# A change to a kernel

A Trainium2 kernel in Tile for eight cores. Each change is traced through the code before it is run; then its result is given, and at the end why.

## The inputs

From the reference program:

~~~python
D_MODEL = 1024
BATCH = 1
SEQ = 1024
DEPTH = 1
CHUNK = 64
D_MIX = D_MODEL
D_POOL = D_MIX // 2
POOL_WINDOWS = (2, 4, 8, 16)
N_POOL_GROUPS = len(POOL_WINDOWS)
POOL_GROUP = D_POOL // N_POOL_GROUPS
D_SGU = D_MIX - D_POOL
SGU_HEADS = 4
SGU_HEAD_DIM = D_SGU // SGU_HEADS
SGU_BLOCK = 128
D_IN = D_POOL + 2 * D_SGU
PEER_HEADS = 8
N_KEYS = 128
N_EXPERTS = N_KEYS * N_KEYS
PEER_TOPK = 16
D_QUERY = 256
D_HALF = D_QUERY // 2
PEER_TOKEN_BLOCK = 128
EPS = 1e-6
kernel_name = "hybrid_pool_sgu_peer_block"
_drawn_inputs = setup_float32
def setup_float32(seed: int = 0) -> dict:
    key = jax.random.key(0)
    ks = jax.random.split(key, 16)
    f32 = jnp.float32
    L, D = DEPTH, D_MODEL
    x = jax.random.normal(ks[0], (BATCH, SEQ, D), f32)
    norm1_g = 1.0 + 0.02 * jax.random.normal(ks[1], (L, D), f32)
    w_in = jax.random.normal(ks[2], (L, D, D_IN), f32) * D ** -0.5
    pool_w = jax.random.normal(ks[3], (L, N_POOL_GROUPS, POOL_GROUP, POOL_GROUP), f32) * POOL_GROUP ** -0.5
    pool_scale = 1.0 + 0.02 * jax.random.normal(ks[4], (L, D_POOL), f32)
    sgu_norm_g = 1.0 + 0.02 * jax.random.normal(ks[5], (L, D_SGU), f32)
    sgu_w = jax.random.normal(ks[6], (L, SGU_HEADS, SGU_BLOCK, SGU_BLOCK), f32) * SGU_BLOCK ** -0.5
    sgu_b = 1.0 + 0.02 * jax.random.normal(ks[7], (L, SGU_HEADS, SGU_BLOCK), f32)
    w_out = jax.random.normal(ks[8], (L, D_MIX, D), f32) * D_MIX ** -0.5
    norm2_g = 1.0 + 0.02 * jax.random.normal(ks[9], (L, D), f32)
    peer_wq = jax.random.normal(ks[10], (L, D, PEER_HEADS * D_QUERY), f32) * D ** -0.5
    peer_keys = jax.random.normal(ks[11], (L, 2, PEER_HEADS, N_KEYS, D_HALF), f32) * D_HALF ** -0.5
    peer_u = jax.random.normal(ks[12], (L, N_EXPERTS, D), f32) * D ** -0.5
    peer_v = jax.random.normal(ks[13], (L, N_EXPERTS, D), f32) * PEER_HEADS ** -0.5
    final_g = 1.0 + 0.02 * jax.random.normal(ks[14], (D,), f32)
    return {"x": x, "norm1_g": norm1_g, "w_in": w_in, "pool_w": pool_w,
            "pool_scale": pool_scale, "sgu_norm_g": sgu_norm_g, "sgu_w": sgu_w,
            "sgu_b": sgu_b, "w_out": w_out, "norm2_g": norm2_g, "peer_wq": peer_wq,
            "peer_keys": peer_keys, "peer_u": peer_u, "peer_v": peer_v,
            "final_g": final_g}
def setup_float32(seed=0):
    import zlib
    import numpy as np
    out = dict(_drawn_inputs(seed))
    spreads = {}
    factors = {'pool_scale': 11.663,
     'sgu_norm_g': 17.765,
     'sgu_b': 16.108,
     'norm2_g': 9.971,
     'final_g': 8.182}
    for name, (base, spread) in spreads.items():
        noise = np.random.default_rng([zlib.crc32(name.encode()), seed]).standard_normal(out[name].shape)
        drawn = base * np.exp(spread * noise) if base else spread * noise
        out[name] = __import__('jax').numpy.asarray(drawn.astype(out[name].dtype))
    for name, factor in factors.items():
        out[name] = (out[name] * factor).astype(out[name].dtype)
    return out
def setup_inputs():
    return {k: jnp.asarray(v).astype(jnp.bfloat16) for k, v in setup_float32(0).items()}
~~~

## The kernel

This version passes the check below. Parts that the changes do not touch are left out, as marked.

~~~python
from contextlib import ExitStack
import numpy as np
import ml_dtypes
import concourse.bass as bass
import concourse.tile as tile
from concourse import mybir
P = 128
ALL = [list(range(8))]
AF = mybir.ActivationFunctionType
OP = mybir.AluOpType
AX = mybir.AxisListType
F32 = mybir.dt.float32
BF = mybir.dt.bfloat16
I32 = mybir.dt.int32
NEG = -3.0e38
WINDOWS = (2, 4, 8, 16)
def input_shard_spec():
    c = ("core_a", "core_b", "hbm")
    return {"peer_wq": (None, None, c), "peer_keys": (None, None, c, None, None)}
def _bands():
    main = np.zeros((8, P, 4, P), np.float32)
    halo = np.zeros((8, 16, 4, 16), np.float32)
    for c in range(8):
        for g, w in enumerate(WINDOWS):
            for t in range(P):
                pos = c * P + t
                n = min(pos + 1, w)
                for s in range(t - n + 1, t + 1):
                    if s >= 0:
# ... lines 30 to 35 left out
def kernel(tc: tile.TileContext, ins: dict, outs: list) -> None:
# ... lines 37 to 46 left out
    iota_i_d = nc.inline_tensor(np.tile(np.arange(P, dtype=np.int32), (P, 1)), name="iotai_c")
    TB, GT = 16, 32
    NS = 40
    ND = P - NS
    T2 = 0
    NU = ND - T2
    DD, XO = NU, NU - 64
    HN = ND - 80
    UB = 12
    iota_e_d = nc.inline_tensor(
        np.tile(np.repeat(np.arange(P, dtype=np.float32), TB), (P, 1)).astype(b16), name="iotae_c")
# ... lines 58 to 66 left out
    ):
# ... lines 68 to 70 left out
        def at(off, shape, dt, name):
            return mem.tile(shape, dt, name=name, offset=off)
        def in_(region, shape, dt, name):
            n = int(np.prod(shape[1:])) * sizes[dt]
            off = cursor[region]
            cursor[region] = off + (n + 31) // 32 * 32
            assert cursor[region] <= limit[region], (region, name)
            return mem.tile(shape, dt, name=name, offset=off)
# ... lines 79 to 83 left out
        def load_w_in(c, k, n, eng=nc.sync):
            eng.dma_start(out=w_in_s[:, c, k:k + n, :], in_=w_in_v[:, c, k:k + n, :])
# ... lines 86 to 128 left out
        EARLY = 4
# ... lines 130 to 135 left out
        def rstd_of(ms, rows, nm, lo=0, eps=1e-6):
            r = in_("G", [P, 1], F32, nm + "_r")
            nc.gpsimd.tensor_scalar(r[lo:lo + rows, :], ms, eps, None, OP.add)
            nc.gpsimd.tensor_tensor(r[lo:lo + rows, :], r[lo:lo + rows, :], mhalf[lo:lo + rows, :], OP.pow)
            return r[lo:lo + rows, :]
        def keep_warm(n):
            for _ in range(n):
                pw = pp.tile([P, 512], F32, name="pw", tag="g")
                nc.tensor.matmul(pw[:], warm[:, 0:P], warm[:], start=True, stop=True)
# ... lines 145 to 149 left out
        pt = pp.tile([P, 1024], BF, name="pt", tag="tr")
# ... lines 151 to 163 left out
        pt = pp.tile([P, 1024], BF, name="pt", tag="tr")
# ... lines 165 to 170 left out
        pt = pp.tile([P, 1024], BF, name="pt", tag="tr")
# ... lines 172 to 177 left out
        pa = pp.tile([P, 512], F32, name="pa", tag="a")
        pv = pp.tile([P, 512], F32, name="pv", tag="b")
        ph = pp.tile([P, 512], F32, name="ph", tag="b")
        pu = pp.tile([P, 512], F32, name="pu", tag="a")
# ... lines 182 to 187 left out
        pt = pp.tile([P, 1024], BF, name="pt", tag="tr")
# ... lines 189 to 202 left out
        pg = pp.tile([P, 512], F32, name="pg", tag="g")
# ... lines 204 to 212 left out
        nc.scalar.activation(a_s[:], pa[:], AF.Copy, scale=r1)
        nc.vector.tensor_scalar(ah_s[:], ph[:], r1h[:], None, OP.mult)
        ug = in_("E1", [P, 512], BF, "ug")
        nc.scalar.activation(ug[:], pu[:], AF.Gelu_apprx_tanh, scale=r1)
        abT = in_("E1", [P, 8, P], BF, "abT")
        pd = pp.tile([P, 512], F32, name="pd", tag="a")
# ... lines 219 to 224 left out
        dT = in_("E1", [P, 512], BF, "dT")
        nc.scalar.copy(dT[:], pd[:])
        py = pp.tile([P, 512], F32, name="py", tag="b")
        for g in range(4):
# ... lines 229 to 233 left out
        uT = pp.tile([P, 1024], BF, name="pt", tag="tr")
# ... lines 235 to 239 left out
        ph0 = pp.tile([P, 512], F32, name="ph0", tag="a")
        ph1 = pp.tile([P, 512], F32, name="ph1", tag="b")
        for n, phn in enumerate((ph0, ph1)):
# ... lines 243 to 248 left out
            if n == 0:
                ms2 = in_("E1", [P, 1], F32, "ms2")
                nc.vector.tensor_scalar(ms2[:], ss2[:, 0:1], 1e-6, None, OP.add)
        r2 = rstd_of(ss2[:, 1:2], P, "n2", eps=ms2[:])
        xb = in_("E1", [P, 1024], BF, "xb")
        xbT = at(104 * 1024, [P, 8, P], BF, "xbT")
        pts = [pp.tile([P, 1024], BF, name="pt", tag=tag) for tag in ("tr", "tr", "g")]
        nc.vector.tensor_scalar(xb[:, 0:512], h_s[:, 0:512], r2, None, OP.mult)
        nc.scalar.activation(xb[:, 512:1024], ph1[:], AF.Copy, scale=r2)
        for pt, ks in ((pts[0], (0, 1, 2)), (pts[1], (5, 6, 7)), (pts[2], (3, 4))):
# ... lines 259 to 267 left out
        xall = at(65536, [P, 8, 8, P], BF, "xall")
        Gsb = [at((96 + 8 * c) * 1024, [P, 8, 16, GT], BF, f"Gs{c}") for c in range(2)]
        Gr = [at((80 + 8 * c) * 1024, [P, 8, 16, GT], BF, f"Gr{c}") for c in range(2)]
        fin = in_("L1", [P, 1024], BF, "fin")
# ... lines 272 to 275 left out
        v_v = v_tab.rearrange("(c i p) d -> c p i d", c=8, p=P)[bass.ds(pid, 1)].rearrange("c p i d -> (c p) i d")
        iota_e = in_("L1", [P, P, TB], BF, "iota_e")
        keysT = in_("G", [P, 2, P], BF, "keysT")
        pt = pp.tile([P, 1024], BF, name="pt", tag="tr")
# ... lines 280 to 283 left out
        for p in range(2):
            pt = pp.tile([P, 1024], BF, name="pt", tag="tr")
            for k in range(8):
                nc.tensor.transpose(pt[:, k * P:(k + 1) * P], wq_s[:, k, p * P:(p + 1) * P], ident[:])
            eng = nc.scalar.copy if p else nc.vector.tensor_copy
            eng(wqT[:, p].rearrange("p k d -> p (k d)"), pt[:])
        wk = at(100 * 1024, [P, 8, 256], BF, "wk")
        for k2 in range(4):
            pk = pp.tile([P, 2, 256], F32, name="pk", tag="a" if k2 % 2 else "b")
            for k in range(2):
                for p in range(2):
                    nc.tensor.matmul(pk[:, k, p * P:(p + 1) * P], wqT[:, p, k2 * 2 + k, :], keysT[:, p, :],
                                     start=True, stop=True)
            eng = nc.scalar.copy if k2 % 2 else nc.vector.tensor_copy
            eng(wk[:, k2 * 2:k2 * 2 + 2, :], pk[:])
        uT_s = at(32 * 1024, [P, 8, 2048], BF, "uT_s")
        def u_transpose(i):
            pt = pp.tile([P, 1024], BF, name="pt", tag="tr")
            for k in range(8):
                nc.tensor.transpose(pt[:, k * P:(k + 1) * P], u_h[i // 8][:, i % 8, k * P:(k + 1) * P], ident[:])
            eng = nc.scalar.copy if i % 3 else nc.vector.tensor_copy
            eng(uT_s[:, :, i * P:(i + 1) * P], pt[:].rearrange("p (k e) -> p k e", e=P))
        for i in range(2):
# ... lines 307 to 317 left out
        def after_exchange(dst):
            nc.gpsimd.tensor_copy(dst, xall[0:1, 0:dst.shape[1], 0, 0:2])
# ... lines 320 to 334 left out
        for q4 in range(4):
            for i in range(2 + q4, min(EARLY, 3 + q4)):
                u_transpose(i)
            pq = pp.tile([P, 512], F32, name="pq", tag="a" if q4 % 2 else "b")
# ... lines 339 to 354 left out
        nc.vector.tensor_scalar(ii[:, :, 0, :], t16[:, :, 0, :].bitcast(I32), 127, 7,
                                OP.bitwise_and, OP.logical_shift_left)
        nc.vector.tensor_scalar(ii[:, :, 1, :], t16[:, :, 1, :].bitcast(I32), 127, None, OP.bitwise_and)
        mx = in_("L1", [P, 8], F32, "mx")
        nc.vector.scalar_tensor_tensor(mx[:], t16[:, :, 0, 0], 1.0, t16[:, :, 1, 0], OP.add, OP.add)
# ... lines 360 to 385 left out
        nc.vector.tensor_scalar(ij[:, 0, :], bb, 7, 127, OP.logical_shift_right, OP.bitwise_and)
        nc.vector.tensor_scalar(ij[:, 1, :], bb, 127, None, OP.bitwise_and)
        nc.vector.tensor_copy(lists[:, 0:2, :], ij[:])
        eg = in_("L1", [P, 8, 16], F32, "eg")
# ... lines 390 to 396 left out
        for lo, hi, sem in ((0, 2, 1), (2, 3, 4)):
            pt = pp.tile([P, 1024], BF, name="pt", tag="tr")
# ... lines 399 to 406 left out
        PZ = {}
        def u_block(b):
            i, hf = b // 2, b % 2
            pz = PZ[b] = pp.tile([P, 512], F32, name="pz", tag="a" if hf else "b")
            for k in range(8):
                nc.tensor.matmul(pz[:, 0:4 * NU], uT_s[:, k, i * P:(i + 1) * P],
                                 xall[:, hf * 4:hf * 4 + 4, k, 0:NU], start=k == 0, stop=k == 7)
        def u_act(b):
            i, hf = b // 2, b % 2
            nc.scalar.activation(act_h[i // 8][:, i % 8, hf * 4:hf * 4 + 4, :],
                                 PZ[b][:, 0:4 * NU].rearrange("p (r t) -> p r t", t=NU), AF.Gelu_apprx_tanh)
# ... lines 418 to 422 left out
        tasks, where = [], {}
        def task(name, eng, cost, deps=(), prio=0.0, fn=None, dma=None, need=None):
            tasks.append((prio, len(tasks), name, eng, cost, tuple(deps), fn, dma, need))
            where[name] = eng
        fin_at, clk = {}, dict(PE=0.0, DVE=0.0, ACT=0.0, POOL=0.0, SP=0.0)
        dma_busy = []
        def dma_end(ready, dur):
            for lo, hi in sorted(dma_busy):
                if ready + dur <= lo:
                    break
                ready = max(ready, hi)
            dma_busy.append((ready, ready + dur))
            return ready + dur
        U1 = 4 * NU * 8 * 0.000515
        VS = (32 - UB) * U1 + 6.0
        ST = 9.2
        NG = NS + T2
        ORDER = list(range(NG))
        TGT = {n: 3.0 + k * (VS + 5.5 * ST - 16.0) / NG for k, n in enumerate(ORDER)}
# ... lines 442 to 445 left out
        ysp = pp.tile([P, 8, 64], F32, name="ysp", tag="tr")
# ... lines 447 to 451 left out
        TMP = (184, 186, 188)
        slots = {"u": [(off, 0.0) for off in (14, 174, 176, 178, 184, 186)], "v": [(off, 0.0) for off in (28, 30, 164, 166, 182, 188)]}
        row, retired = {}, set()
        def take(kind, n):
            slots[kind].sort(key=lambda a: a[1])
            off = slots[kind].pop(0)[0]
            row[kind, n] = (at(off * 1024, [P, 1024], BF, f"{kind}r{n}"), off)
            return row[kind, n][0]
        def release(kind, n, when):
            off = row[kind, n][1]
            if off in TMP and when > VS - 14.0:
                retired.add(off)
            else:
                slots[kind].append((off, when))
        def slot_time(kind):
            def need():
                return min((w for _, w in slots[kind]), default=None)
            return need
        def retire_idle():
            for kind in slots:
                for s in list(slots[kind]):
                    if s[0] in TMP:
                        slots[kind].remove(s)
                        retired.add(s[0])
        def tmp_free():
            return 0.0 if len(retired) == 3 else None
        def fetch_x(k):
            if k < NG:
                n = ORDER[k]
                nc.sync.dma_start(out=xq[k % 4][:].rearrange("(q r) d -> q r d", r=32)[:, 0, :],
                                  in_=xs_d[n + XO:n + XO + 1, :].to_broadcast([4, 1024]))
        def gather(kind, n, tab):
            def fn():
                nc.gpsimd.indirect_dma_start(take(kind, n)[:], None, tab,
                                             bass.IndirectOffsetOnAxis(idx[:, n:n + 1], 0))
            return fn
        by_dve = set()
        def spread(k):
            if k < NG:
                nc.vector.stream_shuffle(xr[k % 2][:].bitcast(F32), xq[k % 4][:].bitcast(F32), [0] * 32)
                fetch_x(k + 4)
        def product(k, n):
            def fn():
                ug, x_n = row["u", n][0], xr[k % 2]
                spread(k + 1)
                if clk["ACT"] > clk["DVE"] + 2.5:
                    by_dve.add(n)
                    nc.vector.scalar_tensor_tensor(ug[:], ug[:], 1.0, x_n[:], OP.mult, OP.mult,
                                                   accum_out=dots[:, n:n + 1])
                    return 1.85
                nc.vector.tensor_tensor(ug[:], ug[:], x_n[:], OP.mult)
            return fn
        def total(n):
            def fn():
                e, ug = slice(n, n + 1), row["u", n][0]
                if n not in by_dve:
                    nc.scalar.activation(ug[:], ug[:], AF.Copy, accum_out=dots[:, e])
                nc.scalar.activation(act_s[:, e], dots[:, e], AF.Gelu_apprx_tanh)
                return 0.15 if n in by_dve else 1.2
            return fn
        def weight(n):
            def fn():
                nc.vector.tensor_tensor(coef[:, n:n + 1], act_s[:, n:n + 1], lT[:, 2, DD + n:DD + n + 1], OP.mult)
            return fn
        def combine(n):
            def fn():
                vr, c = row["v", n][0], n - T2
                for k in range(8):
                    nc.tensor.matmul(ysp[:, k, c:c + 1], vr[:, k * P:(k + 1) * P], coef[:, n:n + 1],
                                     start=True, stop=True)
            return fn
        def make_idx():
            nc.vector.scalar_tensor_tensor(idx[:], lT[:, 0, DD:P], 128.0, lT[:, 1, DD:P], OP.mult, OP.add)
            for k in range(4):
                nc.vector.tensor_copy(xq[k][0:1, 0:2], lT[0:1, 0, 0:2])
                fetch_x(k)
        fin_at["gl"], where["gl"] = 1.7, "SP"
        task("idx", "DVE", 0.4, (), -9.0, make_idx)
        task("x0", "DVE", 0.61, ("idx", "h00"), 1.5, lambda: spread(0))
        for k, n in enumerate(ORDER):
            tg = TGT[n]
            task(f"gu{n}", "POOL", 0.96, ("idx",), tg - 5.0, gather("u", n, u_tab), (0.65, 0.8, 1.5),
                 slot_time("u"))
            prev = (f"tk{ORDER[k - 1]}",) if k else ("x0",)
            task(f"tk{n}", "DVE", 1.23, (f"gu{n}",) + prev, tg, product(k, n))
            task(f"ac{n}", "ACT", 1.2, (f"tk{n}",), tg, total(n))
            task(f"cf{n}", "DVE", 0.07, (f"ac{n}", "gl"), -5.0, weight(n))
            if n >= T2:
                task(f"gv{n}", "POOL", 0.96, ("idx",), tg + 0.5, gather("v", n, v_tab), (0.65, 0.8, 1.5),
                     slot_time("v"))
                task(f"d{n}", "PE", 0.205, (f"cf{n}", f"gv{n}"), 50.0, combine(n))
        def load(dst, src):
            def fn():
                nc.sync.dma_start(out=dst, in_=src)
            return fn
        for k, (nm, dst, src, dur) in enumerate(
                [(f"lv{i}", v_s[:, i:i + 2, :], v_v[:, i:i + 2, :], 1.59) for i in (10, 12, 14)]
                + [("lsel", sel[:].rearrange("p a b -> p (a b)"), sel_d[:, :], 0.8),
                   ("lfg", fg[:], ins["final_g"][:].unsqueeze(0).to_broadcast([P, 1024]), 0.8)]):
            task(nm, "SP", 0.4, (f"tk{ORDER[k + 1]}",), 0.0, load(dst, src), (0.9, dur, 1.5))
        for b in range(UB, 32):
            deps = [f"U{b - 1}"] if b > UB else []
            if b - 4 >= UB:
                deps.append(f"A{b - 4}")
            task(f"U{b}", "PE", U1, deps, 1000.0 + b, lambda b=b: u_block(b))
            task(f"A{b}", "ACT", 0.38, (f"U{b}",), -8.0, lambda b=b: u_act(b))
        AB, Gs, PG = {}, {}, {}
        gfree = [0.0, 0.0]
        def g_time():
            return min(gfree) if gfree else None
        def g_time2():
            return max(gfree) if len(gfree) == 2 else None
        def g_pop():
            gfree.remove(min(gfree))
        def hots(g, part):
            def fn():
                if part == 0:
                    base = 144 if g == 1 else 152
                    AB[g] = (at(base * 1024, [P, P, TB], BF, f"A{g}"),
                             at((base + 4) * 1024, [P, P, TB], BF, f"B{g}"))
                m = min(TB, ND - g * TB)
                src = lT[:, part, g * TB:g * TB + m].unsqueeze(1).to_broadcast([P, P, m])
                if part < 2:
                    nc.vector.tensor_tensor(AB[g][part][:, :, 0:m], iota_e[:, :, 0:m], src, OP.is_equal)
                else:
                    A = AB[g][0]
                    nc.vector.tensor_tensor(A[:, :, 0:m], A[:, :, 0:m], src, OP.mult)
            return fn
        def sums(g, q):
            def fn():
                A, B = AB[g]
                c, o = g // 2, g % 2 * TB
                if o == 0 and q == 0:
                    Gs[c] = Gsb[c] if c < 2 else at(96 * 1024, [P, 8, 16, TB + HN], BF, "Gs2")
                g_pop()
                PG[g, q] = pp.tile([P, 4, P], F32, name="pgm", tag="g")
                for t in range(4):
                    nc.tensor.matmul(PG[g, q][:, t, :], B[:, :, q * 4 + t], A[:, :, q * 4 + t],
                                     start=True, stop=True)
            return fn
        def sums_out(g, q):
            def fn():
                o = g % 2 * TB + q * 4
                nc.scalar.copy(Gs[g // 2][:].rearrange("p s i t -> p (s i) t")[:, :, o:o + 4],
                               PG[g, q][:].rearrange("p t f -> p f t"))
                gfree.append(clk["ACT"] + 1.0)
            return fn
        QS = (4,) * 5 + (HN // 4,)
        G_AT = (3.0, 6.5, 14.0, 21.0, VS + 8.0, VS + 18.0)
        user = {}
        for g in range(6):
            buf = 144 if g == 1 else 152
            wait = [f"so{user[buf]},{q}" for q in range(4)] if buf in user else []
            user[buf] = g
            cost = 0.07 + 1.07 * min(TB, ND - g * TB) / TB
            task(f"h{g}0", "DVE", cost, wait, G_AT[g], hots(g, 0))
            task(f"h{g}1", "DVE", cost, [f"h{g}0"], G_AT[g] + 0.1, hots(g, 1))
            task(f"h{g}2", "DVE", cost, [f"h{g}1", "gl"], G_AT[g] + 0.2, hots(g, 2))
            for q in range(QS[g]):
                deps = [f"h{g}2", f"h{g}1"] + ([f"s{g},{q - 1}"] if q else [])
                if g in (4, 5):
                    deps.append("send0")
                task(f"s{g},{q}", "PE", 0.266, deps, 10.0 + g, sums(g, q), None, g_time)
                task(f"so{g},{q}", "ACT", 0.48, [f"s{g},{q}"], -3.0, sums_out(g, q))
        block = {"cc": cc, "sems": sems}
        def send_gates(c):
            def fn():
                ccn, sem = block["cc"], block["sems"][(2, 3, 0)[c]]
                inc = ccn.remote_dma_broadcast_einops(
                    Gr[c][:].rearrange("p r i t -> p r (i t)"), Gs[c][:].rearrange("p s i t -> p s (i t)"),
                    remote_sem=sem, rearrange="R p S f -> S p R f")
                ccn.wait_inc(sem, inc, acquire=[Gr[c][:]])
            return fn
        for c in range(3):
            deps = [f"so{g},{q}" for g in (2 * c, 2 * c + 1) for q in range(QS[g])]
            if c == 2:
                deps.append("swap")
            task(f"send{c}", "POOL", 0.06, deps, -6.0, send_gates(c), (0.9, 2.92 if c < 2 else 2.2, 0.5))
        late = {}
        def swap():
            cc_stack.close()
            Gr.append(at(32 * 1024, [P, 8, 16, TB + HN], BF, "Gr2"))
            late["Yr"] = [at((48 + 2 * s) * 1024, [P, 1024], BF, f"Yr{s}") for s in range(4)]
            late["Yr"].append(at(56 * 1024, [P, 8, 8 * HN], BF, "Yr4"))
            late["Yr5"] = [at(58 * 1024 + c.start * 2, [P, c.stop - c.start], BF, f"Yr5{n}") for n, c in enumerate(CUT)]
            late["fall"] = at(64 * 1024, [P, 8, 1024], BF, "fall")
            block["cc"] = cc_stack.enter_context(tc.collective(
                replica_groups=ALL, sems=14,
                shared_outs=[late["fall"][:], Gr[2][:]] + [y[:] for y in late["Yr"] + late["Yr5"]]))
            block["sems"] = list(block["cc"].sems)
            retire_idle()
            now = clk["POOL"]
            slots["u"] += [(off, now) for off in (40, 42, 44)]
            slots["v"] += [(46, now)]
        task("swap", "POOL", 0.3, ["A31", "send0", "send1"], -7.0, swap)
        W, Y, YS = {}, {}, {}
        FIRST = (0, 16, 32, 48, 80, 64)
        CUT = (slice(0, 512), slice(512, 768), slice(768, 1024))
        def weigh(s, n):
            def fn():
                m = HN if s == 4 else 16
                if n == 0:
                    W[s] = at((144 + 4 * (s % 2)) * 1024, [P, 16, 8, m], BF, f"W{s}")
                c, o = FIRST[s] // GT, FIRST[s] % GT
                isl = slice(n * 8, (n + 1) * 8)
                nc.vector.tensor_tensor(
                    W[s][:, isl, :, :], act_h[n][:, :, :, FIRST[s]:FIRST[s] + m],
                    Gr[c][:, :, isl, o:o + m].rearrange("p r i t -> p i r t"), OP.mult)
            return fn
        def wrow(s, i):
            return W[s][:, i].rearrange("p r t -> p (r t)")
        def v_block(s, qd):
            def fn():
                if s == 4:
                    if qd == 0:
                        Y[s] = [pp.tile([P, 4, 8 * HN], F32, name=f"yh{n}", tag="ab"[n]) for n in range(2)]
                    for k in (2 * qd, 2 * qd + 1):
                        for i in range(16):
                            nc.tensor.matmul(Y[s][k // 4][:, k % 4, :], v_s[:, i, k * P:(k + 1) * P], wrow(s, i),
                                             start=i == 0, stop=i == 15)
                    return
                if qd == 0:
                    Y[s] = [pp.tile([P, 512], F32, name="y0", tag="a"), pp.tile([P, 512], F32, name="y1", tag="b")]
                if (s, qd) == (5, 6):
                    Y[s].append(pp.tile([P, 512], F32, name="y2", tag="b"))
                if s < 5:
                    work = [(i, n) for i in range(qd * 4, qd * 4 + 4) for n in range(2)]
                else:
                    work = [(i, max(qd // 2 - 1, 0)) for i in
                            (range(qd * 4, qd * 4 + 4) if qd < 4 else range(qd % 2 * 8, qd % 2 * 8 + 8))]
                for i, n in work:
                    sl = CUT[n] if s == 5 else slice(n * 512, (n + 1) * 512)
                    nc.tensor.matmul(Y[s][n][:, 0:sl.stop - sl.start], wrow(s, i), v_s[:, i, sl],
                                     start=i == 0, stop=i == 15)
            return fn
        def y_out(s, n):
            def fn():
                if s == 4:
                    if n == 0:
                        YS[s] = at(186 * 1024, [P, 8, 8, HN], BF, "Ys4")
                    nc.scalar.copy(
                        YS[s][:, :, n * 4:n * 4 + 4, :].rearrange("p r k t -> p k r t"),
                        Y[s][n][:].rearrange("p k (r t) -> p k r t", t=HN))
                    return
                if n == 0:
                    YS[s] = at((186 + 2 * (s % 2)) * 1024, [P, 1024], BF, f"Ys{s}")
                sl = CUT[n] if s == 5 else slice(n * 512, (n + 1) * 512)
                nc.scalar.copy(YS[s][:, sl], Y[s][n][:, 0:sl.stop - sl.start])
            return fn
        def send_y(s, n=None):
            def fn():
                ccn = block["cc"]
                if n is None:
                    dst, src, sem = late["Yr"][s][:], YS[s][:], block["sems"][1 + s]
                else:
                    dst, src = late["Yr5"][n][:], YS[5][:, CUT[n]]
                    sem = block["sems"][(6, 11, 13)[n]]
                how = "R (S a) d -> S (R a) d"
                if s == 4:
                    src, how = src.rearrange("p r k t -> p r (k t)"), "R p S f -> S p R f"
                inc = ccn.remote_dma_broadcast_einops(dst, src, remote_sem=sem, rearrange=how)
                ccn.wait_inc(sem, inc, acquire=[dst])
            return fn
        for s in range(6):
            if True:
                for n in range(2):
                    deps = [f"send{s // 2}", f"A{15 if n == 0 and UB < 16 else 31}" if n or UB < 16 else "A16"]
                    if s >= 2:
                        deps.append(f"V{s - 2},3")
                    else:
                        deps += [f"so1,{q}" for q in range(4)]
                    if n:
                        deps.append(f"w{s}0")
                    task(f"w{s}{n}", "DVE", 0.07 + 0.54 * HN / 16 if s == 4 else 0.61, deps, VS + (s if s < 5 else 4.5) * ST - (12.0 if s == 4 else 7.0) + 3 * n, weigh(s, n))
            for qd in range(8 if s == 5 else 4):
                deps = ["U31" if (s, qd) == (0, 0) else f"V{s},{qd - 1}" if qd else f"V{s - 1},3"]
                if True:
                    deps.append(f"w{s}0")
                    if qd >= 2 or s == 4:
                        deps.append(f"w{s}1")
                if qd == 0 and s >= 2:
                    deps += [f"yo{s - 2},0", f"yo{s - 2},1"]
                task(f"V{s},{qd}", "PE", 32 * 8 * HN * 0.000515 if s == 4 else 1.054 if s == 5 else 2.107, deps, 2000.0 + s * 4 + qd, v_block(s, qd))
            for n in range(2 + s // 5):
                deps = [f"V{s},{3 if s < 4 else n * 2 + 1 if s == 4 else n * 2 + 3}"] + ([f"sy{s - 2}"] if s >= 2 else [])
                task(f"yo{s},{n}", "ACT", 0.3 if s == 4 else 0.48 if s < 5 or n == 0 else 0.27, deps, -4.0 + n * 0.1, y_out(s, n), None, tmp_free)
            if s < 5:
                task(f"sy{s}", "POOL", 0.06, [f"yo{s},0", f"yo{s},1", "swap"], -6.0, send_y(s), (0.9, 0.37 if s == 4 else 0.73, 0.5))
            else:
                for n in range(3):
                    task(f"sy5{n}", "POOL", 0.06, [f"yo5,{n}"], -6.0, send_y(5, n), (0.9, 0.18 if n else 0.37, 0.5))
        F = {}
        ROWS = {0: slice(0, 32), 1: slice(32, 64), 2: slice(64, 128)}
        LAST = slice(64, 96)
        def q_mats(q):
            def fn():
                if q == 2:
                    f0 = pp.tile([P, 1024], BF, name="pt", tag="tr")
                    for k in range(8):
                        nc.tensor.transpose(f0[:, k * P:(k + 1) * P], F["yT"][:, k, :], ident[:])
                    F[q] = (f0[:, 0:512], f0[:, 512:1024])
                    return
                for _ in range(2):
                    g_pop()
                F[q] = tuple(pp.tile([P, 512], F32, name=f"f{n}", tag="g") for n in range(2))
                for e in (2 * q, 2 * q + 1):
                    for n, f in enumerate(F[q]):
                        nc.tensor.matmul(f[:], sel[:, e, :], late["Yr"][e][:, n * 512:(n + 1) * 512],
                                         start=e == 2 * q, stop=e == 2 * q + 1)
            return fn
        def p_split(n):
            def fn():
                if n == 0:
                    F["hi"] = at(156 * 1024, [P, 1024], BF, "h_hi")
                    nc.scalar.copy(F["hi"][:], h_s[:])
                else:
                    F["lo"] = at(158 * 1024, [P, 1024], BF, "h_lo")
                    nc.vector.tensor_tensor(F["lo"][:], h_s[:], F["hi"][:], OP.subtract)
            return fn
        def p_start(n):
            def fn():
                if n == 0:
                    for _ in range(2):
                        g_pop()
                    F[5] = tuple(pp.tile([P, 512], F32, name=f"f{m}", tag="gga"[m])[:, 0:c.stop - c.start]
                                 for m, c in enumerate(CUT))
                for part in ("hi", "lo"):
                    nc.tensor.matmul(F[5][n], ident[:], F[part][:, CUT[n]], start=part == "hi", stop=False)
            return fn
        def p_mats(n):
            def fn():
                nc.tensor.matmul(F[5][n], sel[:, 4, :], late["Yr5"][n][:], start=False, stop=True)
            return fn
        def p_square(n):
            def fn():
                if n == 0:
                    F["fs", 5] = in_("G", [P, 3], F32, "fs5")
                    F["fj", 5] = at(184 * 1024, [P, 1024], BF, "fj5")
                sl = CUT[n]
                nc.scalar.activation(F["fj", 5][LAST, sl], F[5][n][LAST, :], AF.Square, scale=1.0 / 32,
                                     accum_out=F["fs", 5][LAST, n:n + 1])
            return fn
        def p_gain(n):
            def fn():
                if n == 0:
                    F["hg"] = at(152 * 1024, [P, 1024], F32, "hg")
                sl = CUT[n]
                nc.vector.tensor_tensor(F["hg"][LAST, sl], F[5][n][LAST, :], fg[LAST, sl], OP.mult)
            return fn
        def p_scale(n):
            def fn():
                if n == 0:
                    F["fin"] = at(144 * 1024, [P, 1024], BF, "fin5")
                    nc.vector.tensor_scalar(F["fin"][LAST, 0:640], F["hg"][LAST, 0:640], F["r3", 5], None, OP.mult)
                else:
                    nc.scalar.activation(F["fin"][LAST, 640:1024], F["hg"][LAST, 640:1024], AF.Copy,
                                         scale=F["r3", 5])
            return fn
        def p_share():
            sem = block["sems"][12]
            inc = block["cc"].remote_dma_broadcast_einops(
                late["fall"][64:80, :, :], F["fin"][64:80, :], remote_sem=sem, repeat="R p f -> S p R f")
            block["cc"].wait_inc(sem, inc, acquire=[late["fall"][64:80, :, :]])
        def p_store():
            nc.sync.dma_start(out=out[0].rearrange("(r p) d -> p r d", r=8)[64:80, :, :],
                              in_=late["fall"][64:80, :, :])
        def y_turn(part):
            def fn():
                if part == 0:
                    F["yT"] = at(60 * 1024, [P, 8, P], BF, "yT")
                    nc.vector.memset(F["yT"][:], 0.0)
                else:
                    nc.vector.tensor_copy(F["yT"][:, :, ND:P], ysp[:, :, 0:NS])
            return fn
        def y_sum():
            with nc.allow_low_precision("rounded as the other tokens' sums"):
                nc.vector.tensor_reduce(F["yT"][:, :, 80:ND],
                                        late["Yr"][4].rearrange("p r (k t) -> p k t r", t=HN), AX.X, OP.add)
        def q_add(q, n):
            def fn():
                rows, sl = ROWS[q], slice(n * 512, (n + 1) * 512)
                nc.vector.tensor_tensor(h_s[rows, sl], F[q][n][rows, :], h_s[rows, sl], OP.add)
                if q < 2:
                    gfree.append(clk["DVE"] + 0.8)
            return fn
        def q_square(q, n):
            def fn():
                rows, sl = ROWS[q], slice(n * 512, (n + 1) * 512)
                if n == 0:
                    F["fs", q] = in_("G", [P, 2], F32, f"fs{q}")
                    F["fj", q] = at(184 * 1024, [P, 1024], BF, f"fj{q}")
                nc.scalar.activation(F["fj", q][rows, sl], h_s[rows, sl], AF.Square, scale=1.0 / 32,
                                     accum_out=F["fs", q][rows, n:n + 1])
            return fn
        def q_eps(q):
            def fn():
                rows = ROWS.get(q, LAST)
                F["ft", q] = in_("G", [P, 1], F32, f"ft{q}")
                nc.vector.tensor_scalar(F["ft", q][rows, :], F["fs", q][rows, 0:1], 1e-6, None, OP.add)
            return fn
        def p_eps(n):
            def fn():
                if n == 0:
                    F["ft", 5] = in_("G", [P, 1], F32, "ft5")
                nc.gpsimd.tensor_scalar(F["ft", 5][LAST, :], F["fs", 5][LAST, n:n + 1],
                                        F["ft", 5][LAST, :] if n else 1e-6, None, OP.add)
            return fn
        def q_rstd(q):
            def fn():
                rows = ROWS.get(q, LAST)
                n = 2 if q == 5 else 1
                F["r3", q] = rstd_of(F["fs", q][rows, n:n + 1], rows.stop - rows.start, f"nf{q}", lo=rows.start,
                                     eps=F["ft", q][rows, :])
            return fn
        def q_scale(q):
            def fn():
                rows = ROWS[q]
                nc.vector.scalar_tensor_tensor(fin[rows, :], h_s[rows, :], F["r3", q], fg[rows, :],
                                               OP.mult, OP.mult)
            return fn
        PUB = {0: ROWS[0], 1: ROWS[1], 2: slice(80, 96), 3: slice(96, 128)}
        def q_share(q):
            def fn():
                rows, sem = PUB[q], block["sems"][7 + q]
                inc = block["cc"].remote_dma_broadcast_einops(
                    late["fall"][rows, :, :], fin[rows, :], remote_sem=sem, repeat="R p f -> S p R f")
                block["cc"].wait_inc(sem, inc, acquire=[late["fall"][rows, :, :]])
            return fn
        def q_store(q):
            def fn():
                rows = PUB[q]
                eng = nc.scalar if q == 3 else nc.sync
                eng.dma_start(out=out[0].rearrange("(r p) d -> p r d", r=8)[rows, :, :],
                              in_=late["fall"][rows, :, :])
            return fn
        for q in range(3):
            tq = VS + ST * (2 * q + 2 if q < 2 else 4.5) + 4
            if q == 2:
                task("yz", "DVE", 0.6, ["V0,3", "swap"], tq, y_turn(0))
                task("ys", "DVE", 0.65, ["yz", "sy4"], 60.0, y_sum)
                task("yt", "DVE", 0.4, ["yz"] + [f"d{n}" for n in range(T2, NG)], 60.0, y_turn(1))
                task("fm2", "PE", 0.53, ["ys", "yt"], 60.0, q_mats(2))
            else:
                task(f"fm{q}", "PE", 1.06, [f"sy{2 * q}", f"sy{2 * q + 1}"], 60.0, q_mats(q), None, g_time2)
            for n in range(2):
                task(f"fa{q}{n}", "DVE", 0.61, [f"fm{q}"], tq, q_add(q, n))
                task(f"fq{q}{n}", "ACT", 0.62, [f"fa{q}{n}"] + ([f"fq{q}0"] if n else []), tq, q_square(q, n), None,
                     tmp_free)
            task(f"fe{q}", "DVE", 0.08, [f"fq{q}0"], tq, q_eps(q))
            task(f"fr{q}", "POOL", 0.75, [f"fq{q}1", f"fe{q}"], -5.0, q_rstd(q))
            task(f"fo{q}", "DVE", 1.2, [f"fr{q}"], tq, q_scale(q))
            for r in (2, 3) if q == 2 else (q,):
                m = 0.5 if r == 2 else 1.0
                task(f"fb{r}", "POOL", 0.06, [f"fo{q}", "swap" if q else f"gv{NG - 1}"], -5.0, q_share(r),
                     (0.9, 1.46 * m, 0.5))
                task(f"fx{r}", "SP", 0.4, [f"fb{r}"] + (["fx2"] if r == 3 else []), 0.0, q_store(r),
                     (0.9, 1.57 * m, 1.5))
        task("ps0", "ACT", 0.95, ["w50", "w51"] + [f"so5,{q}" for q in range(QS[5])], 500.0, p_split(0))
        task("ps1", "DVE", 1.2, ["ps0"], 500.0, p_split(1))
        for n in range(3):
            task(f"pm{n}", "PE", 0.27 if n else 0.53, ["ps1", "V5,7"] + (["pm0"] if n else []), 60.0 + n,
                 p_start(n), None, None if n else g_time2)
        for n in range(3):
            m = 0.5 if n else 1.0
            task(f"pl{n}", "PE", 0.27 * m, [f"pm{n}", f"sy5{n}"], 59.0, p_mats(n))
            task(f"pq{n}", "ACT", 0.1 + 0.52 * m, [f"pl{n}"], 60.0, p_square(n), None, tmp_free)
            task(f"pg{n}", "DVE", 0.07 + 0.54 * m, [f"pl{n}", f"pq{n}"], 60.0, p_gain(n))
            if n < 2:
                task(f"pe{n}", "POOL", 0.3, [f"pq{n}"] + (["pe0"] if n else []), 0.0, p_eps(n))
        task("pr", "POOL", 0.75, ["pq2", "pe1"], 60.0, q_rstd(5))
        task("po0", "DVE", 0.45, ["pr", "pg0", "pg1", "pg2", "V4,3"], 60.0, p_scale(0))
        task("po1", "ACT", 0.45, ["pr", "po0"], 60.0, p_scale(1))
        task("pb", "POOL", 0.06, ["po0", "po1"], 60.0, p_share, (0.9, 0.73, 1.2))
        task("px", "SP", 0.4, ["pb"], 60.0, p_store, (0.9, 0.8, 1.5))
        left = sorted(tasks)
        while left:
            best = None
            for eng in clk:
                opts = []
                for t in left:
                    if t[3] != eng or any(d not in fin_at for d in t[5]):
                        continue
                    start = clk[eng]
                    for d in t[5]:
                        same = where[d] == eng
                        slack = 0.07 if same else 0.2
                        if eng == "PE" and not same:
                            slack = {"d": 3.0, "s": 2.0, "f": 0.6}.get(t[2][0], 0.3)
                            if t[2][0] == "d" and int(t[2][1:]) >= NG - 8:
                                slack = 1.5
                        start = max(start, fin_at[d] + slack)
                    if t[8]:
                        when = t[8]()
                        if when is None:
                            continue
                        start = max(start, when)
                    opts.append((start, t))
                if opts:
                    lo = min(o[0] for o in opts)
                    pick = next(o for o in opts if o[0] <= lo + 0.08)
                    if best is None or pick[0] < best[0]:
                        best = pick
            assert best, [t[2] for t in left]
            start, t = best
            left.remove(t)
            eng = t[3]
            clk[eng] = start + t[4]
            cost = t[6]()
            if cost:
                clk[eng] = start + cost
            done = clk[eng]
            if t[7]:
                pre, dur, post = t[7]
                done = dma_end(done + pre, dur) + post
            fin_at[t[2]] = done
            if t[2][:2] == "ac":
                release("u", int(t[2][2:]), done)
            if t[2][0] == "d":
                release("v", int(t[2][1:]), done)
        cc_stack.close()
        order_stack.close()
~~~

## The check

Each version is built for the chip and then run in the instruction-level simulator with its race detector on. The run must end, and the outputs must be finite and agree with the reference within bounds. A version can fail by a data race, a semaphore race, a deadlock, NaN or inf, wrong values, a read of memory that it has not written, or a refusal by the build. The simulator fills memory that was never written with NaN and refuses most reads of bytes that still belong to an earlier tile. Tile gives a tile its slot at its first write; tiles of one tag take their slots in the order in which the code first writes them, while other ready work may be reordered; a deadlock over slots is found when the kernel is built.

## Change 1, to the kernel above

~~~diff
--- before.py
+++ after.py
@@ -584,20 +584,21 @@
                 if o == 0 and q == 0:
                     Gs[c] = Gsb[c] if c < 2 else at(96 * 1024, [P, 8, 16, TB + HN], BF, "Gs2")
                 g_pop()
-                PG[g, q] = pp.tile([P, 4, P], F32, name="pgm", tag="g")
-                for t in range(4):
+                m = min(4, ND - g * TB - q * 4)
+                PG[g, q] = pp.tile([P, 4, P], F32, name="pgm", tag="g")[:, 0:m, :]
+                for t in range(m):
                     nc.tensor.matmul(PG[g, q][:, t, :], B[:, :, q * 4 + t], A[:, :, q * 4 + t],
                                      start=True, stop=True)
             return fn
         def sums_out(g, q):
             def fn():
-                o = g % 2 * TB + q * 4
-                nc.scalar.copy(Gs[g // 2][:].rearrange("p s i t -> p (s i) t")[:, :, o:o + 4],
-                               PG[g, q][:].rearrange("p t f -> p f t"))
+                o, m = g % 2 * TB + q * 4, min(4, ND - g * TB - q * 4)
+                nc.scalar.copy(Gs[g // 2][:].rearrange("p s i t -> p (s i) t")[:, :, o:o + m],
+                               PG[g, q].rearrange("p t f -> p f t"))
                 gfree.append(clk["ACT"] + 1.0)
             return fn
-        QS = (4,) * 5 + (HN // 4,)
-        G_AT = (3.0, 6.5, 14.0, 21.0, VS + 8.0, VS + 18.0)
+        QS = (4,) * 5 + (-(-HN // 4),)
+        G_AT = (3.0, 6.5, 14.0, 21.0, VS + 4.0, VS + 12.0)
         user = {}
         for g in range(6):
             buf = 144 if g == 1 else 152
@@ -786,7 +787,7 @@
             def fn():
                 if n == 0:
                     F["fs", 5] = in_("G", [P, 3], F32, "fs5")
-                    F["fj", 5] = at(184 * 1024, [P, 1024], BF, "fj5")
+                    F["fj", 5] = at(62 * 1024, [P, 1024], BF, "fj5")
                 sl = CUT[n]
                 nc.scalar.activation(F["fj", 5][LAST, sl], F[5][n][LAST, :], AF.Square, scale=1.0 / 32,
                                      accum_out=F["fs", 5][LAST, n:n + 1])
@@ -892,7 +893,7 @@
                 task("yt", "DVE", 0.4, ["yz"] + [f"d{n}" for n in range(T2, NG)], 60.0, y_turn(1))
                 task("fm2", "PE", 0.53, ["ys", "yt"], 60.0, q_mats(2))
             else:
-                task(f"fm{q}", "PE", 1.06, [f"sy{2 * q}", f"sy{2 * q + 1}"], 60.0, q_mats(q), None, g_time2)
+                task(f"fm{q}", "PE", 1.06, [f"sy{2 * q}", f"sy{2 * q + 1}", f"so5,{QS[5] - 1}"], 60.0, q_mats(q), None, g_time2)
             for n in range(2):
                 task(f"fa{q}{n}", "DVE", 0.61, [f"fm{q}"], tq, q_add(q, n))
                 task(f"fq{q}{n}", "ACT", 0.62, [f"fa{q}{n}"] + ([f"fq{q}0"] if n else []), tq, q_square(q, n), None,
@@ -936,7 +937,7 @@
                         same = where[d] == eng
                         slack = 0.07 if same else 0.2
                         if eng == "PE" and not same:
-                            slack = {"d": 3.0, "s": 2.0, "f": 0.6}.get(t[2][0], 0.3)
+                            slack = {"d": 3.0, "s": 1.3, "f": 0.6}.get(t[2][0], 0.3)
                             if t[2][0] == "d" and int(t[2][1:]) >= NG - 8:
                                 slack = 1.5
                         start = max(start, fin_at[d] + slack)
~~~

### Trace

1. The hunks, in order.
 - `sums`: a width `m`; `PG[g, q]` becomes a slice of the tag "g" PSUM tile; loop of `m` matmuls.
 - `sums_out`: `m` columns of `Gs`, source `PG[g, q].rearrange`.
 - `QS[5]` rounds up; `G_AT[4]` and `G_AT[5]` become VS+4 and VS+12.
 - `fj5` moves from 184 KiB to 62 KiB.
 - `fm0` and `fm1` gain a dependency on the last `so5`.
 - The planner's PE slack for names starting with "s" falls from 2.0 to 1.3.

2. Constants. NS=40, so ND = 88 = NU, HN = 8, TB = 16. `-(-HN // 4)` = 2 and `HN // 4` = 2, so `QS` is still (4,4,4,4,4,2). For `m = min(4, ND - g * TB - q * 4)`: g=0,q=0 gives min(4,88)=4; g=4,q=3 gives min(4,12)=4; g=5,q=0 gives min(4,8)=4; g=5,q=1 gives min(4,4)=4. Every trip has m=4. The rounding and the tail code have no numeric effect here.

3. Shapes of the copy. For g=5,q=1, o = 16+4 = 20, writing columns 20:24 of `Gs2`, whose last dimension is TB+HN = 24. That is in bounds, and `send2` sends 24 columns that are all written: g=4 gives 0:16, g=5 gives 16:24. For g=0..3, o+m reaches 32 = GT at most.

4. Is an access pattern in `PG` usable where a tile was? `PG[g, q][:, t, :]` slices a slice, as `F[5][n][LAST, :]` slices the already sliced `F[5]` tile. `.rearrange("p t f -> p f t")` is a method of access patterns. The slice 0:4 covers the whole tile, so the addresses are [P,4,128] fp32 = 2048 bytes, one PSUM bank. ScalarE reads fp32 PSUM and writes bf16 SBUF, both legal by the Trainium skill's PSUM page. Operands closed.

5. What lives at 62 KiB? `uT_s` covers 32 to 64 KiB ([8,2048] bf16 = 32768 bytes). After `swap`: Gr2 is 8·16·24·2 = 6144 bytes at 32..38; gather rows at 40, 42, 44, 46 end at 48; Yr0..3 take 48..56; Yr4 takes 8·64·2 = 1024 bytes from 56; Yr5 takes 58..60; yT takes 8·128·2 = 2048 bytes at 60..62; `fall` starts at 64. `fj5` is 1024·2 = 2048 bytes, 62..64. It meets no printed late tile and no remote destination.

6. Is `uT_s` still read when `fj5` is first written? `pq0` needs `pl0`, that needs `pm0`, which needs "V5,7"; the V chain starts from "U31", the last reader of `uT_s`. The tile order supplies the wait, as it does for yT over the same old tile. `fj5` is only a sink: `p_square` writes it, and the result that is used is `accum_out` into `fs5`. The `in_` regions' bases are in left-out lines; iota_e, in region L1, is read while `uT_s` is live, so L1 holding these bytes is not suggested by anything printed.

7. `tmp_free` still gates `pq`, although `fj5` no longer uses 184. Can that stall it? `yo` and `fq` use the same gate, so it has opened before `pq0`: `sy50` itself needs `yo5,0`. Leaving 184 KiB also removes an overlap with `fj0..fj2`.

8. Does the new edge close a cycle? `fm0` needs so5,1, which needs s5,1, s5,0, h52, h51, h50, and the four `so4`, whose sums need send0 and `h4*`; `h40` needs the four `so3`. None of these depends on `fm`, `fa` or `fq`. The sums take tag "g" by `g_pop()` one at a time, and each `sums_out` appends one back. With so5,1 done, all 18 or 22 sums have been returned: 5·4+2 = 22 pops and 22 appends. So `gfree` holds both entries when `fm0` asks through `g_time2`.

9. Could `pm0` take both "g" slots before `fm1`, leaving `fm1` without slots and tripping `assert best`? `pm0` waits on "V5,7". V4,0 needs w40, which needs send2, which needs all `so5`; so the new edge is met before V4 begins. V4 and V5 last 4·1.05 + 8·1.05, about 12.6 µs of PE time. `fm0` is 1.06, its two adds 1.22, then `fm1` becomes ready: sy3 follows V3. At equal time, priority 60 beats V's 2000, and `fm1` precedes `pm0` in the sort (same 60.0, lower index). `fa10` and `fa11` append the slots back for `pm0`. The order holds with several microseconds to spare.

10. Earlier h4 and h5. `A`/`B` for g=4,5 use 152..160 KiB, and `wait` lists the four `so` of the last user (g=3, then g=4). W uses 144..152, free of them. `h_hi` at 156 and `h_lo` at 158 come in `ps0`, after both `so5`; `hg` at 152 follows later still. `Gs2` at 96..102 KiB lies over Gs0 (96..104): the sums carry the "send0" dependency, and the first write by ScalarE waits for the earlier tile's last reader, the remote send. If that wait were released only at `cc_stack.close()`, an early `so4` could stand in front of work on ACT; but `swap` itself needs A31, around VS = 20·1.45+6 = 35 µs, while h40's key is 39. Low risk, not settled by the printed lines.

11. Does a later `fm0` disturb `h_s`? `p_split` reads all of `h_s` while `q_add(0)` may change rows 0:32 between `hi` and `lo`. Only rows LAST, 64:96, of `F[5]` are read, and `ident` keeps rows apart. `q_add(2)` touches 64:128, but yT is zero for tokens 64..79, so the published rows 64:80 are unaffected; rows 80:96 of `fin5` are not shared.

12. The slack changes only the planned start times. The emission still takes a task only when every dependency is in `fin_at`, so program order stays topological on every engine. All cores emit the same program, and each index of `block["sems"]` after `swap` (0, 1..5, 6, 7..10, 11, 12, 13) serves one transfer, so reordering merges no increments.

13. Weighing. The tail arithmetic is idle at HN=8, the moved scratch lies in an unused 2 KiB, and the new edge is acyclic. The riskiest new access is `fj5` at 62 KiB; it is closed by yT ending at 62 and `fall` starting at 64, with "V5,7" behind "U31". What remains is the altered schedule and the early write of `Gs2`. The forecast is a pass.

Verdict before the run: it passes the check (chance of passing: 85 in 100).

### Result

The version passed the check.

## Why change 1 passed

A near version deadlocked:

~~~text
concourse.bass_interp.DeadlockException: Deadlock detected!
Tile fj2_2551 (needed by I-2552, InstActivation from kernel.py::843) is waiting for a slot of tag 'offset=188416 bytes=2048 bufs=1 align_bytes=32' of pool 'mem' (bufs=1); all of that tag's slots are held by fj5_2537.
If the tiles on a line above must be live at the same time, raise bufs= for their tag or give some of them another tag.
If tiles on the same bytes must be live at the same time, give one of them other bytes, for example with offset= or a larger ring window.
[cut]
~~~

From that version to this one:

~~~diff
--- before.py
+++ after.py
@@ -585,6 +585,7 @@
                     Gs[c] = Gsb[c] if c < 2 else at(96 * 1024, [P, 8, 16, TB + HN], BF, "Gs2")
                 g_pop()
-                PG[g, q] = pp.tile([P, 4, P], F32, name="pgm", tag="g")
-                for t in range(4):
+                m = min(4, ND - g * TB - q * 4)
+                PG[g, q] = pp.tile([P, 4, P], F32, name="pgm", tag="g")[:, 0:m, :]
+                for t in range(m):
                     nc.tensor.matmul(PG[g, q][:, t, :], B[:, :, q * 4 + t], A[:, :, q * 4 + t],
                                      start=True, stop=True)
@@ -592,10 +593,10 @@
         def sums_out(g, q):
             def fn():
-                o = g % 2 * TB + q * 4
-                nc.scalar.copy(Gs[g // 2][:].rearrange("p s i t -> p (s i) t")[:, :, o:o + 4],
-                               PG[g, q][:].rearrange("p t f -> p f t"))
+                o, m = g % 2 * TB + q * 4, min(4, ND - g * TB - q * 4)
+                nc.scalar.copy(Gs[g // 2][:].rearrange("p s i t -> p (s i) t")[:, :, o:o + m],
+                               PG[g, q].rearrange("p t f -> p f t"))
                 gfree.append(clk["ACT"] + 1.0)
             return fn
-        QS = (4,) * 5 + (HN // 4,)
+        QS = (4,) * 5 + (-(-HN // 4),)
         G_AT = (3.0, 6.5, 14.0, 21.0, VS + 4.0, VS + 12.0)
         user = {}
@@ -787,5 +788,5 @@
                 if n == 0:
                     F["fs", 5] = in_("G", [P, 3], F32, "fs5")
-                    F["fj", 5] = at(184 * 1024, [P, 1024], BF, "fj5")
+                    F["fj", 5] = at(62 * 1024, [P, 1024], BF, "fj5")
                 sl = CUT[n]
                 nc.scalar.activation(F["fj", 5][LAST, sl], F[5][n][LAST, :], AF.Square, scale=1.0 / 32,
~~~

The place that broke in the near version is the scratch that `p_square` shares with `q_square`. `fj5` is first written by `pq0` and written again by `pq1` and `pq2`; `fj2` is first written by `fq20`. No listed dependency orders the two sets of ACT tasks, so the planner may put `fq20` between `pq0` and `pq2`.

In the near version both tiles are `at(184 * 1024, ...)`, which is 188416 bytes, the tag in the message, with bufs=1. The message says that `fj2_2551` waits for the slot held by `fj5_2537`. Likely a later `pq1` or `pq2` keeps `fj5` unreleased, yet stands behind the waiting `fq20` on ACT: a cycle.

`at(62 * 1024, ...)` gives `fj5` its own bytes, 62 to 64 KiB, between `yT` (60 to 62) and `fall` (64). The interleaving then makes neither tile wait for the other's slot. The old tile there, `uT_s`, has its last reader `U31` far ahead of `pq0`. That the tag has one slot is in the message; that a slot is freed only after every access to its tile is how Tile releases tiles.

The passing kernel also had `fj5` at 184 KiB; likely only its emission order, which kept the two sets apart, protected it. The `m` and `QS` edits change no number at HN=8.

On a chip. No chip run of this version is shown, and a pass in the simulator leaves that open.

The trace in hindsight. The forecast was right. Steps 5 and 6 decided it: 62 to 64 KiB is free when `fj5` is written. Step 7 touches the real danger, "removes an overlap with fj0..fj2", without following it to the slot cycle.

Step 8, "all 18 or 22 sums": the count is 5·4+2 = 22. Step 12, "changes only the planned start times": start times choose the emission order, and an order that respects every dependency can still deadlock over a slot, as the near run shows.

Steps 9 and 10 rest partly on estimated times; step 6 guesses at the left-out region bounds. Step 10 also sets the key of `h40`, 39, against a time, but a key only ranks tasks that can start at about the same moment, so it does not hold `h40` back until then. It places `h_lo` in `ps0` as well; `p_split(1)` makes it in `ps1`, which follows `ps0`, so the conclusion stands. The pass settles, for the simulator, the doubt over `Gs2` in step 10 and the altered schedule.

To carry over. When a change shifts the planner's order and `tc.manual_schedule()` makes the engines keep it, check each pair of one-buffer tiles on the same offset: if one is written by several tasks of one engine and no dependency keeps the other tile's first write, on that same engine, out from between them, the order alone decides whether the build deadlocks.
